# A change to a kernel

A Trainium2 kernel in raw Bass. Each change is traced through the code before it is run; then its result is given, and at the end why.

## The inputs

From the reference program:

~~~python
D_MODEL = 1024
BATCH = 1
SEQ = 256
DEPTH = 4
N_MIXERS = 3
N_MEM = 256
GRID_W = 64
HEAD_DIM = 64
ROPE_THETA = 10000.0
LN_EPS = 1e-5
RMS_EPS = 1e-6
MASK_VALUE = -1e30
FNET_GROUPS = 4
GQA_Q_HEADS = D_MODEL // HEAD_DIM
GQA_KV_HEADS = GQA_Q_HEADS // 4
Q_BLOCK = 128
DIL_PAIRS = ((128, 1), (512, 4), (2048, 16))
DIL_GROUPS = len(DIL_PAIRS)
DIL_HEADS = D_MODEL // HEAD_DIM
DIL_WIDTH = DIL_GROUPS * DIL_HEADS * HEAD_DIM
MEM_HEADS = 4
MEM_WIDTH = MEM_HEADS * HEAD_DIM
BRANCH_WIDTH = D_MODEL
INNER = BRANCH_WIDTH + MEM_WIDTH
TAIL = INNER + MEM_WIDTH
COLS_A = TAIL
COLS_B = GQA_Q_HEADS * HEAD_DIM + 2 * GQA_KV_HEADS * HEAD_DIM + TAIL
COLS_C = 3 * DIL_WIDTH + TAIL
N_LAYERS_A = (DEPTH + 2) // 3
N_LAYERS_B = (DEPTH + 1) // 3
N_LAYERS_C = DEPTH // 3
DEEPNORM_ALPHA = (2.0 * DEPTH) ** 0.25
DEEPNORM_BETA = (8.0 * DEPTH) ** -0.25
DEPTH_2 = 2
CHUNK = 128
D_MIX = D_MODEL
GMLP_HEADS = 4
GMLP_HEAD_DIM = 64
GMLP_W = GMLP_HEADS * GMLP_HEAD_DIM
SSD_HEADS = 6
def setup_inputs(seed=0):
    out = dict(first_inputs(seed))
    for name, value in second_inputs(seed + 1).items():
        if name != "x":
            out[name + "_2"] = value
    return out
def setup_inputs(seed=0):
    import zlib
    import numpy as np
    out = dict(_drawn_inputs(seed))
    spreads = {}
    factors = {'mem': 2.999,
     'w_mem_kv': 2.778,
     'q_norm_g': 8.0,
     'k_norm_g': 8.0,
     'gmlp_v_norm_g_2': 21.351,
     'gmlp_b_s_2': 8.0,
     'ssd_conv_b_2': 2.865,
     'ssd_norm_g_2': 4.023,
     'mla_q_norm_g_2': 8.0,
     'mla_kv_norm_g_2': 8.0,
     'final_norm_g_2': 22.465,
     'norm_mlp_g_2': 2.864}
    for name, (base, spread) in spreads.items():
        noise = np.random.default_rng([zlib.crc32(name.encode()), seed]).standard_normal(out[name].shape)
        drawn = base * np.exp(spread * noise) if base else spread * noise
        out[name] = __import__('jax').numpy.asarray(drawn.astype(out[name].dtype))
    for name, factor in factors.items():
        out[name] = (out[name] * factor).astype(out[name].dtype)
    return out
~~~

## The kernel

This version passes the check below. Parts that the changes do not touch are left out, as marked.

~~~python
from contextlib import ExitStack
import numpy as np
import concourse.bass as bass
from concourse import mybir
F32 = mybir.dt.float32
F32R = mybir.dt.float32r
I32 = mybir.dt.int32
ACT = mybir.ActivationFunctionType
ALU = mybir.AluOpType
AX = mybir.AxisListType
P = 128
S = 256
NB = S // P
D = 1024
KT = D // P
DH = 64
N_MEM = 256
MASKED = -1e30
BIG = 3.0e38
MEM_HEADS = 4
MEM_W = MEM_HEADS * DH
# ... lines 22 to 25 left out
PROBS = 4
# ... lines 27 to 51 left out
RAW_SLOTS = 3
SPLIT_SLOTS = 3
UNIT = 2048
# ... lines 55 to 109 left out
def build(nc, A, out):
    _, n_kept = constants()
    with ExitStack() as ctx:
        def sb(name, shape, dt=F32):
            return ctx.enter_context(nc.sbuf_tensor(name, shape, dt))
        w_raw = sb("w_raw", [P, RAW_SLOTS, UNIT])
        w_hi = sb("w_hi", [P, SPLIT_SLOTS, UNIT], F32R)
        w_lo = sb("w_lo", [P, SPLIT_SLOTS, UNIT], F32R)
# ... lines 118 to 140 left out
        banks_all = ctx.enter_context(nc.psum_tensor("bank", [P, 8, 512], F32))
        bank = [banks_all[:, i, :] for i in range(8)]
# ... lines 143 to 149 left out
        class Steps:
            def __init__(self, name):
                self.sem = ctx.enter_context(nc.semaphore(name))
                self.order, self.made, self.unit = {}, 0, {}
                every.append(self)
            def at(self, key):
                return self.order.setdefault(key, len(self.order) + 1)
            def after(self, key):
                return self.sem, self.at(key)
            def next(self, key):
                self.made += 1
                assert self.at(key) == self.made, (key, self.at(key), self.made)
                self.unit[key] = len(units) - 1
                return 1
        every = []
        product_done = Steps("product_done")
        act_read = Steps("act_read")
        dve_read = Steps("dve_read")
        tiles_read = Steps("tiles_read")
        tiles_scaled = Steps("tiles_scaled")
        state_read = Steps("state_read")
# ... lines 171 to 176 stand in the diff
        a_exp = Steps("a_exp")
        row_stats = Steps("row_stats")
        row_scales = Steps("row_scales")
        xbc_scaled = Steps("xbc_scaled")
        rows_normal = Steps("rows_normal")
        rows_normal_v = Steps("rows_normal_v")
        h_rounded = Steps("h_rounded")
# ... lines 184 to 217 left out
        state_in = Steps("state_in")
        mixer_out = Steps("mixer_out")
        row_out = Steps("row_out")
        end_scale = Steps("end_scale")
        half_out = Steps("half_out")
        vector_step = Steps("vector_step")
        w_loaded = [ctx.enter_context(nc.semaphore(f"w_loaded{i}")) for i in range(RAW_SLOTS)]
# ... lines 225 to 231 stand in the diff
        ws_loaded = ctx.enter_context(nc.semaphore("ws_loaded"))
        gf_loaded = ctx.enter_context(nc.semaphore("gf_loaded"))
        stored = ctx.enter_context(nc.semaphore("stored"))
        units = []
        unit_done = {}
        open_unit = {}
        down_done = {}
        left = {}
# ... lines 240 to 248 left out
        x_in = view(0, NB, D)
# ... lines 250 to 299 left out
        def tile_place(j):
            return (split_t if j < 2 else masked)[:, j % 2, :]
# ... lines 302 to 326 left out
        def rows_of(w, k0, kts, c0, n):
            return w[k0:k0 + kts * P, c0:c0 + n].rearrange("(k p) n -> p k n", p=P), kts, n
# ... lines 329 to 379 left out
        def _(pe):
            def unit(source):
                u = len(units)
                units.append(source)
                pe.wait_ge(w_split.sem, w_split.at(u))
                slot, (_, kts, n) = u % SPLIT_SLOTS, source
                return u, [w[:, slot, 0:kts * n].rearrange("p (k n) -> p k n", k=kts) for w in (w_hi, w_lo)]
            def mm3(o, lhs, rhs, start, stop):
                nc.tensor.matmul(o, lhs[0], rhs[0], start=start, stop=False)
                nc.tensor.matmul(o, lhs[0], rhs[1], start=False, stop=False)
                return nc.tensor.matmul(o, lhs[1], rhs[0], start=False, stop=stop)
# ... lines 391 to 393 left out
            def rT(k, b=None):
                cols = slice(0, S) if b is None else slice(b * P, (b + 1) * P)
                return r_hi[:, k, cols], r_lo[:, k, cols]
# ... lines 397 to 408 left out
            def feature_major(key, b, source, act, reader=act_read, hidden=None, between=None):
                if b in left:
                    pe.wait_ge(*left[b])
                left[b] = reader.after(key)
                o = bank[b]
                u, w = unit(source)
                _, kts, n = source
                tiles = n // P
                step = kts if hidden is None else 2
                for k0 in range(0, kts, step):
                    if hidden is not None:
                        pe.wait_ge(h_ready.sem, h_ready.at((hidden, k0 // 2)))
                    for m in range(tiles):
                        for k in range(k0, k0 + step):
                            i = mm3(o[:, m * S:(m + 1) * S], [a[:, k, m * P:(m + 1) * P] for a in w], act(k),
                                    k + m == 0, k == kts - 1 and m == tiles - 1)
                    if between is not None and k0 == 0:
                        between()
                i.then_inc(product_done.sem, product_done.next(key))
                unit_done[u] = key
# ... lines 429 to 550 left out
            def residual(L, n, bs=range(NB)):
                for b in bs:
                    if 2 * n + b in left:
                        pe.wait_ge(*left[2 * n + b])
                    if (n, b) == (1, 0):
                        left[2 * n + b] = rows_normal_v.after((L, 0))
                    elif (n, b) == (0, 1) and L == LAYER_NAMES[len(LAYERS) - 1]:
                        left[2 * n + b] = rows_normal_v.after((L, 1))
                    else:
                        left[2 * n + b] = rows_normal.after((L, b, n))
# ... lines 561 to 563 left out
            def out_unit(L, i, n, k0, kts, bs=range(NB), turned=None):
                if bs[0] == 0:
                    open_unit[L, n, k0] = unit(rows_of(A["w_out"][i], k0 * P, kts, n * 512, 512))
                u, w = open_unit[L, n, k0]
                for b in bs:
                    for k in range(kts):
                        if n == 0 and b == 0 and k % 2 == 0:
                            pe.wait_ge(r_ready.sem, r_ready.at((L, (k0 + k) // 2)))
                        m = mm3(bank[2 * n + b][:, :], rT(k0 + k, b), [a[:, k, :] for a in w], False, k0 + k == 7)
# ... lines 573 to 578 left out
                unit_done[u] = (L, "wo", n, NB - 1) if k0 == 4 else ("unit", u)
# ... lines 580 to 583 left out
            for j in range(4):
                transposes(("mem", "t", j), 4 + j,
                           [mem_in[:, b, k * P:(k + 1) * P] for k in (2 * j, 2 * j + 1) for b in range(NB)], r_ready)
            pe.wait_ge(rows_a_loaded, 16 * ROW_A_DMAS)
            left[0] = act_read.after(("cols", "a"))
            nc.tensor.transpose(bank[0][:, 0:N_COL_A], rows_a, ident[0:N_COL_A, 0:N_COL_A])\
                .then_inc(product_done.sem, product_done.next(("cols", "a")))
            for _ in range(6):
# ... lines 592 to 598 stand in the diff
            left[5] = act_read.after(("mem", "v"))
            o = bank[5]
            for b in range(NB):
                for k in range(KT):
                    i = mm3(o[:, b * MEM_W:(b + 1) * MEM_W], rT(k, b), [a[:, k, :] for a in w], k == 0, k == KT - 1)
                if b == 0:
                    hidden_from_rows("in", 0)
            i.then_inc(product_done.sem, product_done.next(("mem", "v")))
            unit_done[u] = ("mem", "v")
            for li, (kind, j) in enumerate(LAYERS):
                L = f"{kind}{j}"
                if li == 1:
# ... lines 611 to 613 left out
                    left[2] = act_read.after(("cols", "b"))
                    nc.tensor.transpose(bank[2][:, 0:N_COL_B], rows_b, ident[0:N_COL_B, 0:N_COL_B])\
                        .then_inc(product_done.sem, product_done.next(("cols", "b")))
                if kind == "a":
                    w = A["w_in_a"][j]
                    def spectrum():
# ... lines 620 to 622 left out
                        for g, b in [(g, b) for g in range(4) for b in range(NB)] if j == 0 else [(g, b) for b in range(NB) for g in range(4)]:
# ... lines 624 to 626 left out
                            left[n_b] = (spectrum_read if b == 0 else dve_read).after((L, "f1", g, b))
                            if j == 1:
                                pe.wait_ge(h_ready.sem, h_ready.at((L, b, g)))
                            for k in range(2):
                                i = mm3(bank[n_b][:, 0:2 * HALF], hT(2 * g + k, b), (dft_hi[:, k, :], dft_lo[:, k, :]), k == 0, k == 1)
# ... lines 632 to 1030 left out
            for l in range(2):
# ... lines 1032 to 1196 left out
                def mix_out(n, kh, bs=range(NB), ks=range(4)):
                    first = (n, kh, ks[0]) == (0, 0, 2) or (n, kh, ks[0]) == (1, 0, 0)
# ... lines 1199 to 1278 left out
                def up(e):
                    for u in range(2):
# ... lines 1281 to 1285 left out
                        at, w = unit(rows_of(A["mlp_w1_2"][l], 0, KT, (2 * e + u) * 256, 256))
                        step = 2 if e + u == 0 else KT
                        for k0 in range(0, KT, step):
                            if e + u == 0:
                                pe.wait_ge(h_ready.sem, h_ready.at(((L, "mlp"), k0 // 2)))
                            for m in range(2):
                                o = bank[2 * u + m]
                                for k in range(k0, k0 + step):
                                    hi, lo = [a[:, k, m * P:(m + 1) * P] for a in w]
                                    nc.tensor.matmul(o, hi, h_both[:, k, :, :].rearrange("p a s -> p (a s)"), start=k == 0, stop=False)
                                    i = nc.tensor.matmul(o[:, 0:S], lo, h_hi[:, k, :], start=False, stop=k == KT - 1)
# ... lines 1297 to 1299 left out
                        unit_done[at] = key
                def down(e):
                    for u in range(2):
                        pe.wait_ge(r_ready.sem, r_ready.at((L, "up", e, u)))
                    for n in range(2):
                        token_major([(L, "dn", n, b) for b in range(NB)], [4 + 2 * n, 5 + 2 * n],
                                    [rows_of(A["mlp_w2_2"][l], e * 512, 4, n * 512, 512)],
                                    lambda k, b: rT(4 * (e % 2) + k, b), reader=dve_read, opened=e == 0, closed=e == 7,
                                    midway=(lambda: stream_tiles(("d1", "mix"), ("d0", "dn"), 0)) if (l, e, n) == (0, 7, 1) else None)
                    down_done[L, e] = unit_done[len(units) - 1]
# ... lines 1310 to 1314 left out
        N_UNITS = len(units)
        @block.sync
        def _(sp):
            def load_unit(u):
                source, kts, n = units[u]
                dst = w_raw[:, u % RAW_SLOTS, 0:kts * n].rearrange("p (k n) -> p k n", k=kts)
                if len(source.shape) == 3:
                    sp.dma_start(dst, source).then_inc(w_loaded[u % RAW_SLOTS], 16)
                else:
                    for part in range(2):
                        sp.dma_start(dst[:, :, part * n // 2:(part + 1) * n // 2], source[:, :, part, :]).then_inc(w_loaded[u % RAW_SLOTS], 16)
# ... lines 1326 to 1336 stand in the diff
            late = CONST_AT["axial_cos"][0]
            sp.dma_start(const[:, P:late], A["const"][:, P:late]).then_inc(consts_loaded, 16)
            for u in range(RAW_SLOTS, N_UNITS):
                sp.wait_ge(w_split.sem, w_split.at(u - RAW_SLOTS))
                load_unit(u)
                if u == RAW_SLOTS + 1:
                    at = 0
                    for nm in ("norm_mix_g_2", "norm_mlp_g_2", "ssd_conv_w_2", "ssd_conv_b_2", "mla_q_norm_g_2", "mla_kv_norm_g_2",
                               "ssd_norm_g_2", "gmlp_b_s_2"):
                        a = A[nm]
                        flat = a.rearrange("l n -> (l n)") if len(a.shape) == 2 else a.rearrange("l k n -> (l k n)")
                        n = flat.shape[0] // P
                        sp.dma_start(rows_b[at:at + n, :], flat.rearrange("(k p) -> k p", p=P)).then_inc(rows_b_loaded, 16)
                        at += n
                    at = 0
                    for nm in ("q_norm_g", "k_norm_g", "gmlp_v_norm_g_2", "ssd_dt_bias_2", "ssd_a_log_2", "ssd_d_2"):
                        flat = A[nm].rearrange("l n -> (l n)")
                        n = flat.shape[0]
                        sp.dma_start(row[:, at:at + n], flat.partition_broadcast(P)).then_inc(rows_b_loaded, 16)
                        at += n
                if u == 2 * RAW_SLOTS:
                    sp.dma_start(const[:, late:], A["const"][:, late:n_kept]).then_inc(tables_loaded, 16)
                for l, key in enumerate((("c0", "wo", 1, 1), ("d0", "wst"))):
                    if u == product_done.unit[key] + RAW_SLOTS + 1:
                        sp.wait_ge(product_done.sem, product_done.at(key))
                        sp.dma_start(ws_raw, A["gmlp_w_s_2"][l].rearrange("h t s -> t h s")).then_inc(ws_loaded, 16)
            sp.wait_ge(product_done.sem, product_done.at(("d1", "co", 1)))
            sp.dma_start(gf, A["final_norm_g_2"].partition_broadcast(P)).then_inc(gf_loaded, 16)
            sp.wait_ge(row_out.sem, row_out.at(0))
            sp.dma_start(out[0, 0:P, :], z[:, 0, :]).then_inc(stored, 16)
            sp.wait_ge(half_out.sem, half_out.at(1))
            sp.dma_start(out[0, P:S, 0:512], z[:, 1, 0:512]).then_inc(stored, 16)
            sp.wait_ge(row_out.sem, row_out.at(1))
            sp.dma_start(out[0, P:S, 512:], z[:, 1, 512:]).then_inc(stored, 16)
            sp.wait_ge(stored, 16 * 3)
        @block.gpsimd
        def _(pool):
            at = 0
            for a in (A["ln_in_g"], A["ln_in_b"], A["ln_g"], A["ln_b"]):
# ... lines 1376 to 1380 left out
        def _(act):
            def round_unit(u):
                _, kts, n = units[u]
                act.wait_ge(w_loaded[u % RAW_SLOTS], 16 * sum(len(units[n][0].shape) - 2 for n in range(u % RAW_SLOTS, u + 1, RAW_SLOTS)))
                if u >= SPLIT_SLOTS:
                    act.wait_ge(product_done.sem, product_done.at(unit_done[u - SPLIT_SLOTS]))
                nc.scalar.activation(w_hi[:, u % SPLIT_SLOTS, 0:kts * n], w_raw[:, u % RAW_SLOTS, 0:kts * n], ACT.Copy).then_inc(w_rounded.sem, w_rounded.next(u))
# ... lines 1388 to 1390 left out
            def evac(key, dst, src, func=ACT.Copy, scale=1.0, bias=0.0, ahead=SPLIT_SLOTS):
# ... lines 1392 to 1394 left out
                nc.scalar.activation(dst, src, func, scale=scale, **args).then_inc(act_read.sem, act_read.next(key))
# ... lines 1396 to 1404 left out
            def half_hi(nxt, b, j, there):
                act.wait_ge(there.sem, there.made if there is tiles_scaled else there.at((L, "zt", b, j)))
                nc.scalar.activation(h_hi[:, 2 * j:2 * j + 2, b * P:(b + 1) * P], tile_slot(j), ACT.Copy).then_inc(h_rounded.sem, h_rounded.next((nxt, b, j)))
            def normal_rows(L, b, n):
                act.wait_ge(row_stats.sem, row_stats.at((L, b)))
                nc.scalar.activation(z[:, b, n * 512:(n + 1) * 512], bank[2 * n + b][:, :], ACT.Identity,
                                     scale=S_(8 + b, 1), bias=S_(10 + b, 1)).then_inc(rows_normal.sem, rows_normal.next((L, b, n)))
            def spectrum(L, j, g):
# ... lines 1413 to 1415 left out
                nc.scalar.activation(spectra[:, 0, g, 0, :, :], o[:, :, 0:P], ACT.Copy)
                nc.scalar.activation(spectra[:, 0, g, 1, :, :], o[:, :, P:0:-1], ACT.Copy).then_inc(spectrum_read.sem, spectrum_read.next((L, "f1", g, 0)))
            def hidden_halves_hi(L, nxt, gain, shift):
                fourier = nxt[0] == "a"
                normal_rows(L, 0, 0)
                for j in (0, 2, 3):
# ... lines 1422 to 1425 left out
                    for m in range(2):
                        k = 2 * j + m
                        ins = nc.scalar.activation(tile_slot(j)[:, m, :], bank[4 + j][:, m * P:(m + 1) * P], ACT.Identity,
                                                   scale=gain[:, k:k + 1], bias=shift[:, k:k + 1])
# ... lines 1430 to 1435 left out
                    normal_rows(L, 1, 0)
                    normal_rows(L, 1, 1)
                for j in range(4):
                    if fourier:
                        for g in ((0, 1), (2,), (3,), ())[j]:
                            spectrum(nxt, 1, g)
                    half_hi(nxt, 1, j, tiles_read)
# ... lines 1443 to 1455 stand in the diff
            evac(("mem", "k"), flat2(mkT[:, :, :]), bank[4][:, :], ahead=0)
            gain, shift = ln_cols(0)
            for j, what in ((1, "scaled"), (0, "hi"), (1, "hi"), (3, "scaled"), (2, "hi"), (3, "hi")):
                if what == "scaled":
# ... lines 1460 to 1466 stand in the diff
                    act.wait_ge(there.sem, there.at(("in", "zt", j)))
                    nc.scalar.activation(h_hi[:, 2 * j:2 * j + 2, :], tile_place(j).rearrange("p (m s) -> p m s", m=2), ACT.Copy).then_inc(h_rounded.sem, h_rounded.next(("a0", j)))
            round_unit(3)
            evac(("mem", "v"), flat2(mv[:, :, :]), bank[5][:, :], ahead=0)
            act.wait_ge(ident_loaded, 16)
            act.wait_ge(consts_loaded, 32)
            nc.scalar.activation(flat2(dft_hi[:, :, :]), const_once, ACT.Copy)
            nc.scalar.activation(ident_r[:], ident, ACT.Copy).then_inc(tables_rounded.sem, tables_rounded.next(0))
            round_weights(("a0", "qm"), 1)
            for li, (kind, j) in enumerate(LAYERS):
# ... lines 1477 to 1479 left out
                if kind == "a":
                    def pair_exp(q):
                        round_weights((L, "s", q, 1), SPLIT_SLOTS - 1)
                        for par in range(2):
                            act.wait_ge(product_done.sem, product_done.at((L, "s", q, par)))
                            act.wait_ge(row_max.sem, row_max.at((L, q, par)))
                            for b in range(NB):
                                n = 4 * (q % 3) + 2 * par + b
                                ins = nc.scalar.activation(b_slot(q, par)[:, b * S:(b + 1) * S], bank[4 + par][:, b * S:(b + 1) * S], ACT.Exp,
                                                           bias=S_(256 + n, 1), accum_out=S_(268 + n, 1))
# ... lines 1490 to 1495 left out
                    def sines(t):
# ... lines 1497 to 1501 left out
                        nc.scalar.activation(sine_sums(t), sums[:, :, N_COS:S], ACT.Copy).then_inc(sines_read.sem, sines_read.next((L, "f2", t)))
# ... lines 1503 to 1524 left out
                elif kind == "b":
# ... lines 1526 to 1538 left out
                    def heads(q):
# ... lines 1540 to 1545 left out
                        if q < len(B_PAIRS):
                            round_weights((L, "s", q, 1), SPLIT_SLOTS - 1)
                            for par in range(2):
# ... lines 1549 to 1552 left out
                                for b in range(NB):
                                    n = 4 * (q % 3) + 2 * par + b
                                    ins = nc.scalar.activation(b_slot(q, par)[:, b * S:(b + 1) * S], bank[4 + par][:, b * S:(b + 1) * S], ACT.Exp,
                                                               bias=S_(256 + n, 1), accum_out=S_(268 + n, 1))
# ... lines 1557 to 1593 left out
                else:
                    def pair_exp(q):
                        kind, _, _ = C_PAIRS[q]
                        round_weights((L, "s", q, 1), 0)
                        for par in range(2):
                            sl, pr = 2 * (q % 2) + par, c_slot(q, par)
                            act.wait_ge(product_done.sem, product_done.at((L, "s", q, par)))
                            if kind == "m":
# ... lines 1602 to 1604 left out
                                for b in range(NB):
                                    ins = nc.scalar.activation(pr[:, b * S:(b + 1) * S], bank[4 + par][:, b * S:(b + 1) * S], ACT.Exp,
                                                               bias=S_(16 + 4 * sl + b, 1), accum_out=S_(32 + 4 * sl + b, 1))
                                    if b == 1:
                                        ins.then_inc(scores_read.sem, scores_read.next((L, "s", q, par)))
                            else:
                                act.wait_ge(dve_read.sem, dve_read.at((L, "s", q, par)))
                                nc.scalar.activation(pr, pr, ACT.Exp, scale=-1.0,
                                                     bias=S_(16 + 4 * sl, 1), accum_out=S_(32 + 4 * sl, 1)).then_inc(exp_done.sem, exp_done.next((L, q, par)))
# ... lines 1614 to 1655 left out
                    def v_section(vh, turned, before):
                        for i in range(6):
                            heads("v", vh, i, turned=(turned, 2) if i == before else None)
                            if i % 2:
                                if (vh, i) == (1, 1):
                                    act.wait_ge(product_done.sem, product_done.at((L, "ao", 1)))
                                for b in range(NB):
# ... lines 1663 to 1665 left out
                                    nc.scalar.activation(cv[:, b, i // 2, :], bank[C_BANK["v", vh, i // 2, b]][:, :], ACT.Copy).then_inc(values_read.sem, values_read.next(key))
# ... lines 1667 to 1670 left out
                    for n, u in enumerate(C_EARLY_GATES):
                        heads("gates", n, turned=(1, 2) if n == 1 else None)
                        if u == "qm":
                            round_weights((L, "qm"), 1)
                            act.wait_ge(product_done.sem, product_done.at((L, "qm")))
                            nc.scalar.activation(flat2(c_qmT), bank[C_BANK["gates", n, 0]][:, :], ACT.Copy, scale=0.125).then_inc(gate_read.sem, gate_read.next((L, "qm")))
# ... lines 1677 to 1701 left out
                else:
# ... lines 1703 to 1705 left out
                    gain, shift = ln_cols(li + 1)
                    def tile_scaled(j):
                        act.wait_ge(product_done.sem, product_done.at((L, "zt", j)))
                        for m in range(2):
                            k, half = 2 * j + m, slice(m * S, (m + 1) * S)
# ... lines 1711 to 1733 left out
            for l in range(2):
# ... lines 1735 to 1758 left out
                def pair_exp(p):
                    for h in (2 * p, 2 * p + 1):
# ... lines 1761 to 1763 left out
                        for b, (c0, c1) in enumerate(((0, P), (P, P + S))):
# ... lines 1765 to 1768 left out
                            nc.scalar.activation(prob[:, h % PROBS, c0:c1], masked[:, h % 2, c0:c1], ACT.Exp, scale=-1.0,
                                                        bias=S_(16 + 4 * (h % PROBS) + b, 1), accum_out=S_(32 + 4 * (h % PROBS) + b, 1)).then_inc(exp_done.sem, exp_done.next((L, h, b)))
# ... lines 1771 to 1803 left out
                for n in range(2):
                    for b in range(NB):
# ... lines 1806 to 1809 left out
                        nc.scalar.activation(kvtok[:, b, n * 384:(n + 1) * 384].rearrange("p (h d) -> p h d", h=3)[:, :, DH:P], o[:, :, DH:P], ACT.Copy).then_inc(act_read.sem, act_read.next(key))
# ... lines 1811 to 1815 left out
                nc.scalar.activation(xs[:, 0, :], bank[XS_BANK[0]][:, 0:SSD_W], ACT.Copy).then_inc(act_read.sem, act_read.next((L, "xs", 0)))
# ... lines 1817 to 1841 left out
                nc.scalar.activation(r_hi[:, 4, :], bank[MIXER_BANK[1]][:, 0:S], ACT.Identity, scale=col("ssd", l)[:, 2:3]).then_inc(split_hi.sem, split_hi.next((L, "bt", 1)))
                head_tiles(2)
                pair_exp(0)
                act.wait_ge(product_done.sem, product_done.at((L, "at")))
                nc.scalar.activation(flat2(r_hi[:, 0:2, :]), bank[GATING_BANK][:, :], ACT.Copy).then_inc(split_hi.sem, split_hi.next((L, "at")))
# ... lines 1847 to 1852 left out
                nc.scalar.activation(flat2(r_hi[:, 5:7, :]), bank[HEAD_BANK[0]][:, :], ACT.Copy).then_inc(split_hi.sem, split_hi.next((L, "co", 0)))
# ... lines 1854 to 1856 left out
                nc.scalar.activation(r_hi[:, 7, :], bank[HEAD_BANK[1]][:, 0:S], ACT.Copy).then_inc(split_hi.sem, split_hi.next((L, "co", 1)))
# ... lines 1858 to 1861 left out
                for e in range(8):
# ... lines 1863 to 1866 left out
                    for u in range(2):
# ... lines 1868 to 1873 left out
                        nc.scalar.activation(low, up_sums(e, u, 1), ACT.Copy).then_inc(up_low.sem, up_low.next(key))
# ... lines 1875 to 1878 left out
                        nc.scalar.activation(flat2(r_hi[:, t0:t0 + 2, :]), split_t[:, u, :], ACT.Copy).then_inc(square_hi.sem, square_hi.next(key))
# ... lines 1880 to 1887 left out
            nc.scalar.activation(z[:, 1, 0:512], z[:, 1, 0:512], ACT.Copy, scale=S_(9, 1)).then_inc(half_out.sem, half_out.next(1))
        @block.vector
        def _(dve):
            v = nc.vector
            def weights(key, ahead=SPLIT_SLOTS - 1):
                for u in range(w_split.made, min(N_UNITS, product_done.unit[key] + 1 + ahead)):
                    _, kts, n = units[u]
                    s, m = u % SPLIT_SLOTS, kts * n
                    dve.wait_ge(w_rounded.sem, w_rounded.at(u))
                    v.tensor_tensor(w_lo[:, s, 0:m], w_raw[:, u % RAW_SLOTS, 0:m], w_hi[:, s, 0:m].bitcast(F32), ALU.subtract)\
                        .then_inc(w_split.sem, w_split.next(u))
            def product(key, ahead=SPLIT_SLOTS - 1):
                weights(key, ahead)
# ... lines 1901 to 1910 left out
            MUL, ADD, SUB = ALU.mult, ALU.add, ALU.subtract
            def rsqrt(y, a, t):
                ts(y.bitcast(I32), a.bitcast(I32), 1, None, ALU.logical_shift_right)
                ts(y.bitcast(I32), y.bitcast(I32), -1.0, float(0x5F3759DF), MUL, ADD)
                for n in range(3):
                    tt(t, y, y, MUL)
                    stt(t, a, -0.5, t, MUL, MUL)
                    stt(y, t, 1.5, y, ADD, MUL)
            def flat2(a):
                return a.rearrange("p a b -> p (a b)")
            def split(hi, lo, value):
                link(v.tensor_copy(hi, value))
                return v.tensor_tensor(lo, value, hi.bitcast(F32), SUB)
            def first_tiles():
                gain, shift = ln_cols(0)
                for j in (0, 2):
# ... lines 1927 to 1933 stand in the diff
                    there = tiles_scaled if j % 2 else tiles_read
                    dve.wait_ge(there.sem, there.at(("in", "zt", j)))
                    dve.wait_ge(h_rounded.sem, h_rounded.at(("a0", j)))
                    v.tensor_tensor(h_lo[:, pair, :], tile_place(j).rearrange("p (m s) -> p m s", m=2), h_hi[:, pair, :].bitcast(F32), SUB).then_inc(h_ready.sem, h_ready.next(("a0", j)))
                dve.wait_ge(h_ready.sem, h_ready.made)
            def tile_slot(j):
                return split_t[:, j // 2, j % 2 * 256:j % 2 * 256 + 256].rearrange("p (m s) -> p m s", m=2)
            def hidden_halves(L, nxt, gain, shift):
                def half_lo(b, j):
                    pair, cols = slice(2 * j, 2 * j + 2), slice(b * P, (b + 1) * P)
                    dve.wait_ge(h_rounded.sem, h_rounded.at((nxt, b, j)))
                    v.tensor_tensor(h_lo[:, pair, cols], tile_slot(j), h_hi[:, pair, cols].bitcast(F32), SUB).then_inc(h_ready.sem, h_ready.next((nxt, b, j)))
                def scaled(b, j):
                    product((L, "zt", b, j), 1)
                    for m in range(2):
                        k = 2 * j + m
                        ins = v.tensor_scalar(tile_slot(j)[:, m, :], bank[turn_bank(nxt, b, j)][:, m * P:(m + 1) * P], gain[:, k:k + 1], shift[:, k:k + 1], MUL, ADD)
# ... lines 1951 to 1955 left out
                v.tensor_scalar(z[:, 0, 512:], bank[2][:, :], S_(152, 1), S_(8, 1), SUB, MUL).then_inc(rows_normal_v.sem, rows_normal_v.next((L, 0)))
# ... lines 1957 to 1964 left out
                weights((L, "zt", 1, 0), 1)
# ... lines 1966 to 1992 left out
            def normal_half(L, src):
                v.tensor_scalar(z[:, 1, 0:512], src, S_(154, 1), S_(9, 1), SUB, MUL).then_inc(rows_normal_v.sem, rows_normal_v.next(L))
            def gated(L, j, key, src, parts=range(3), ahead=SPLIT_SLOTS - 1):
                t, pair = split_t[:, 0, :], slice(2 * j, 2 * j + 2)
                for part in parts:
# ... lines 1998 to 2003 left out
                    else:
                        dve.wait_ge(gated_hi.sem, gated_hi.at((L, j)))
                        v.tensor_tensor(flat2(r_lo[:, pair, :]), t, flat2(r_hi[:, pair, :]).bitcast(F32), SUB).then_inc(r_ready.sem, r_ready.next((L, j)))
                        dve.wait_ge(r_ready.sem, r_ready.made)
            def gated_tokens(L, j, key, src):
# ... lines 2009 to 2016 left out
                for p0, p1, m0, m1 in MIRRORED:
                    n, of = p1 - p0, at - len(SELF_MIRROR)
                    v.tensor_tensor(both[:, :, p0:p1], sums[:, :, at:at + n], sines[:, :, of:of + n], ADD)
                    ins = v.tensor_tensor(both[:, :, m1 - 1:m0 - 1:-1], sums[:, :, at:at + n], sines[:, :, of:of + n], SUB)
# ... lines 2021 to 2038 left out
                            tt(o4[:, :, r, :], s4[:, :, r, :], g4[:, :, 1 - r, :], MUL)
            def normalise(i, parts):
                n = len(parts)
                link(v.reciprocal(S_(52 + 2 * (i % PROBS), n), S_(32 + 4 * (i % PROBS), n)))
                return S_(52 + 2 * (i % PROBS), n)
            for j in range(4):
# ... lines 2045 to 2053 stand in the diff
                    weights(("mem", "v"), 0)
                row_norm("in", b)
            normal_half("in", x_in[:, 1, 0:512])
            weights(("a0", "qm"), 0)
            dve.wait_ge(act_read.sem, act_read.at(("cols", "a")))
            first_tiles()
            weights(("a0", "qm"))
            dve.wait_ge(consts_loaded, 32)
            dve.wait_ge(tables_rounded.sem, tables_rounded.at(0))
            v.tensor_tensor(flat2(dft_lo[:, :, :]), const_once, flat2(dft_hi[:, :, :]).bitcast(F32), SUB).then_inc(tables_split.sem, tables_split.next("lo"))
            for li, (kind, j) in enumerate(LAYERS):
                L = f"{kind}{j}"
                if kind == "a":
# ... lines 2067 to 2071 left out
                    if j == 1:
                        weights((L, "qm"), 1)
# ... lines 2074 to 2085 left out
                    weights((L, "gate", 0))
                    if j == 0:
                        rope_gains()
                    for of in (0, 1, 4, 2, 3):
                        key = (L, "mo") if of == 4 else (L, "f2", of)
                        weights(key, SPLIT_SLOTS if of == 3 else SPLIT_SLOTS - 1)
# ... lines 2092 to 2096 left out
                elif kind == "b":
# ... lines 2098 to 2120 left out
                    def rope_q(half, b):
                        s3, rb = rope(b, half * 512, 8, 0, b_sq[:, b, :], 8 + 16 * half + 8 * b)
                        v.tensor_tensor(s3, s3, rb, MUL).then_inc(roped.sem, roped.next((L, "q", half, b)))
# ... lines 2124 to 2181 left out
                else:
# ... lines 2183 to 2211 left out
                    def pair_max(q):
                        kind, _, b = C_PAIRS[q]
                        for par in range(2):
# ... lines 2215 to 2219 left out
                            else:
                                if q >= 2:
                                    product((L, "t", q - 2, par), 0)
                                v.tensor_tensor_reduce(out=c_slot(q, par), in0=bank[4 + par][:, :], in1=mask[:, b, :], scale=-1.0,
                                                       scalar=BIG, op0=ADD, op1=ALU.min, accum_out=S_(16 + 4 * sl, 1)).then_inc(dve_read.sem, dve_read.next((L, "s", q, par)))
# ... lines 2225 to 2281 left out
                else:
# ... lines 2283 to 2286 left out
                    v.tensor_scalar(z[:, 0, 512:], bank[2][:, :], S_(152, 1), S_(8, 1), SUB, MUL).then_inc(rows_normal_v.sem, rows_normal_v.next((L, 0)))
# ... lines 2288 to 2291 left out
                    v.tensor_scalar(z[:, 1, 0:512], bank[1][:, :], S_(154, 1), S_(9, 1), SUB, MUL).then_inc(rows_normal_v.sem, rows_normal_v.next((L, 1)))
                    dve.wait_ge(act_read.sem, act_read.at(("cols", "b")))
                    gain, shift = ln_cols(li + 1)
                    for j in (0, 2):
                        product((L, "zt", j), 1)
                        for m in range(2):
                            k, half = 2 * j + m, slice(m * S, (m + 1) * S)
# ... lines 2299 to 2321 left out
            for l in range(2):
# ... lines 2323 to 2395 left out
                def cumulated():
# ... lines 2397 to 2400 left out
                    v.tensor_tensor(S_(124, 6), cum[:, 12:18], cum[:, 0:6], SUB).then_inc(steps_in.sem, steps_in.next((L, "end")))
# ... lines 2402 to 2459 left out
                def state_rows():
                    t3 = split_t[:, 0, 0:SSD_W]
                    for c in range(NB):
                        product((L, "yd", c), 1)
                        v.tensor_tensor(y_b[:, c, :], y_b[:, c, :], bank[YD_BANK[c]][:, 0:SSD_W], ADD).then_inc(state_read.sem, state_read.next((L, "yd", c)))
# ... lines 2465 to 2497 left out
                def split_lo(key, dst, src, hi, flow, gain=None):
                    dve.wait_ge(split_hi.sem, split_hi.at(key))
                    if gain is None:
                        v.tensor_tensor(dst, src, hi.bitcast(F32), SUB).then_inc(flow.sem, flow.next(key))
# ... lines 2502 to 2506 left out
                def pair_max(p):
                    for h in (2 * p, 2 * p + 1):
                        product((L, "s", h), 0)
                        o = bank[MLA_SCORE_BANK[h]]
                        for b, (c0, c1) in enumerate(((0, P), (P, P + S))):
# ... lines 2512 to 2515 left out
                            ins = v.tensor_tensor_reduce(out=masked[:, h % 2, c0:c1], in0=o[:, c0:c1], in1=K("causal")[:, c0:c1] if b == 0 else K("causal")[:, P:P + S],
                                                      scale=-1.0, scalar=BIG, op0=ADD, op1=ALU.min, accum_out=S_(16 + 4 * (h % PROBS) + b, 1))
# ... lines 2518 to 2618 left out
                for e in range(8):
# ... lines 2620 to 2623 left out
                    for u in range(2):
# ... lines 2625 to 2636 left out
                        v.tensor_tensor(flat2(r_lo[:, t0:t0 + 2, :]), f, flat2(r_hi[:, t0:t0 + 2, :]).bitcast(F32), SUB).then_inc(r_ready.sem, r_ready.next(key))
# ... lines 2638 to 2670 left out
~~~

## The check

Each version is built for the chip and then run in the instruction-level simulator with its race detector on. The run must end, and the outputs must be finite and agree with the reference within bounds. A version can fail by a data race, a semaphore race, a deadlock, NaN or inf, wrong values, a read of memory that it has not written, or a refusal by the build. The simulator fills memory that was never written with NaN and refuses most reads of bytes that still belong to an earlier tile. The race detector takes semaphore waits and drains, with what follows from them, as order. Queue order serves between TensorE's matmuls and transposes, except in the row-tile case below; on another engine it does not order a compute instruction's write after an earlier compute instruction's read, whatever the distance. It also counts as data races, when nothing orders them, two engines on one PSUM bank and 32-partition quadrant, reads included; two matmuls from different row tiles of one tiling mode into one bank and quadrant; and two Pool instructions in which different Q7 cores both read or both write the same 16 partitions, the cores being counted from each operand's start partition. A wait on an engine's compute instruction covers its earlier compute instructions. Most reads of SBUF or PSUM bytes last written under another tensor's name are refused, padding included.

## Change 1, to the kernel above

~~~diff
--- before.py
+++ after.py
@@ -171,6 +171,8 @@
         gating_read = Steps("gating_read")
         out_read = Steps("out_read")
         w_rounded = Steps("w_rounded")
+        first_rounded = Steps("first_rounded")
+        first_split = Steps("first_split")
         w_split = Steps("w_split")
         tables_rounded = Steps("tables_rounded")
         tables_split = Steps("tables_split")
@@ -225,7 +227,7 @@
         ident_loaded = ctx.enter_context(nc.semaphore("ident_loaded"))
         consts_loaded = ctx.enter_context(nc.semaphore("consts_loaded"))
         tables_loaded = ctx.enter_context(nc.semaphore("tables_loaded"))
-        x_loaded = ctx.enter_context(nc.semaphore("x_loaded"))
+        x_loaded = [ctx.enter_context(nc.semaphore(f"x_loaded{b}")) for b in range(NB)]
         mem_loaded = ctx.enter_context(nc.semaphore("mem_loaded"))
         rows_a_loaded = ctx.enter_context(nc.semaphore("rows_a_loaded"))
         rows_b_loaded = ctx.enter_context(nc.semaphore("rows_b_loaded"))
@@ -592,7 +594,20 @@
                 nc.tensor.matmul(bank[3][:, :], ident, mem_in[:, 0, 0:512], start=True, stop=True)
             for j in range(4):
                 pe.wait_ge(r_ready.sem, r_ready.at(("mem", "t", j)))
-            feature_major(("mem", "k"), 4, rows_of(A["w_mem_kv"], 0, KT, 0, MEM_W), rT)
+            pe.wait_ge(*left[4])
+            left[4] = act_read.after(("mem", "k"))
+            units.append(rows_of(A["w_mem_kv"], 0, KT, 0, MEM_W))
+            first = [w[:, 0, 0:KT * MEM_W].rearrange("p (k n) -> p k n", k=KT) for w in (w_hi, w_lo)]
+            for kh in range(2):
+                if kh == 0:
+                    pe.wait_ge(first_split.sem, first_split.at(0))
+                else:
+                    pe.wait_ge(w_split.sem, w_split.at(0))
+                for m in range(2):
+                    for k in range(4 * kh, 4 * kh + 4):
+                        i = mm3(bank[4][:, m * S:(m + 1) * S], [a[:, k, m * P:(m + 1) * P] for a in first], rT(k), k + m == 0, k == KT - 1 and m == 1)
+            i.then_inc(product_done.sem, product_done.next(("mem", "k")))
+            unit_done[0] = ("mem", "k")
             u, w = unit(rows_of(A["w_mem_kv"], 0, KT, MEM_W, MEM_W))
             if 5 in left:
                 pe.wait_ge(*left[5])
@@ -1326,11 +1341,8 @@
             sp.dma_start(const[:, 0:P], A["const"][:, 0:P]).then_inc(ident_loaded, 16)
             sp.dma_start(mem_in, A["mem"][0].rearrange("(b p) d -> p b d", p=P)).then_inc(mem_loaded, 16)
             load_unit(0)
-            xv = A["x"][0].rearrange("(c b a) d -> a b c d", a=4, b=4)
-            for a in range(4):
-                for b in range(4):
-                    p0 = (a % 2) * 64 + b * 16
-                    sp.dma_start(x_in[p0:p0 + 16, a // 2, :], xv[a, b]).then_inc(x_loaded, 16)
+            for b in range(NB):
+                sp.dma_start(x_in[:, b, :], A["x"][0, b * P:(b + 1) * P, :]).then_inc(x_loaded[b], 16)
             load_unit(1)
             load_unit(2)
             sp.dma_start(const_once, A["const"][:, n_kept:]).then_inc(consts_loaded, 16)
@@ -1443,13 +1455,15 @@
             for j in range(4):
                 act.wait_ge(product_done.sem, product_done.at(("mem", "t", j)))
                 nc.scalar.activation(flat2(r_hi[:, 2 * j:2 * j + 2, :]), bank[4 + j][:, :], ACT.Copy).then_inc(split_hi.sem, split_hi.next(("mem", j)))
-            round_unit(0)
+            act.wait_ge(w_loaded[0], 16)
+            nc.scalar.activation(w_hi[:, 0, 0:UNIT // 2], w_raw[:, 0, 0:UNIT // 2], ACT.Copy).then_inc(first_rounded.sem, first_rounded.next(0))
+            nc.scalar.activation(w_hi[:, 0, UNIT // 2:], w_raw[:, 0, UNIT // 2:], ACT.Copy).then_inc(w_rounded.sem, w_rounded.next(0))
             evac(("cols", "a"), col_a[:], bank[0][:, 0:N_COL_A], ahead=0)
             round_unit(1)
-            act.wait_ge(x_loaded, 256)
             for b, n in BY_SCALAR:
                 if b == 1:
                     round_unit(2)
+                act.wait_ge(x_loaded[b], 16)
                 act.wait_ge(row_stats.sem, row_stats.at(("in", b)))
                 nc.scalar.activation(z[:, b, n * 512:(n + 1) * 512], x_in[:, b, n * 512:(n + 1) * 512], ACT.Identity,
                                      scale=S_(8 + b, 1), bias=S_(10 + b, 1)).then_inc(rows_normal.sem, rows_normal.next(("in", b, n)))
@@ -1460,7 +1474,7 @@
                     act.wait_ge(product_done.sem, product_done.at(("in", "zt", j)))
                     for m in range(2):
                         k, half = 2 * j + m, slice(m * S, (m + 1) * S)
-                        ins = nc.scalar.activation(tile_place(j)[:, half], bank[j][:, half], ACT.Identity, scale=gain[:, k:k + 1], bias=shift[:, k:k + 1])
+                        ins = nc.scalar.activation(tile_place(j)[:, half].rearrange("p (a b c) -> p a b c", a=4, b=4), bank[j][:, half].rearrange("p (c b a) -> p a b c", a=4, b=4), ACT.Identity, scale=gain[:, k:k + 1], bias=shift[:, k:k + 1])
                     ins.then_inc(tiles_scaled.sem, tiles_scaled.next(("in", "zt", j)))
                 else:
                     there = tiles_scaled if j % 2 else tiles_read
@@ -1927,7 +1941,7 @@
                     product(("in", "zt", j), 1)
                     for m in range(2):
                         k, half = 2 * j + m, slice(m * S, (m + 1) * S)
-                        ins = v.tensor_scalar(tile_place(j)[:, half], bank[j][:, half], gain[:, k:k + 1], shift[:, k:k + 1], MUL, ADD)
+                        ins = v.tensor_scalar(tile_place(j)[:, half].rearrange("p (a b c) -> p a b c", a=4, b=4), bank[j][:, half].rearrange("p (c b a) -> p a b c", a=4, b=4), gain[:, k:k + 1], shift[:, k:k + 1], MUL, ADD)
                     ins.then_inc(tiles_read.sem, tiles_read.next(("in", "zt", j)))
                 for j in range(4):
                     pair = slice(2 * j, 2 * j + 2)
@@ -2045,9 +2059,12 @@
                 dve.wait_ge(split_hi.sem, split_hi.at(("mem", j)))
                 v.tensor_tensor(flat2(r_lo[:, 2 * j:2 * j + 2, :]), bank[4 + j][:, :], flat2(r_hi[:, 2 * j:2 * j + 2, :]).bitcast(F32), SUB)\
                     .then_inc(r_ready.sem, r_ready.next(("mem", "t", j)))
-            weights(("mem", "k"), 0)
-            dve.wait_ge(x_loaded, 256)
+            dve.wait_ge(first_rounded.sem, first_rounded.at(0))
+            v.tensor_tensor(w_lo[:, 0, 0:UNIT // 2], w_raw[:, 0, 0:UNIT // 2], w_hi[:, 0, 0:UNIT // 2].bitcast(F32), SUB).then_inc(first_split.sem, first_split.next(0))
+            dve.wait_ge(w_rounded.sem, w_rounded.at(0))
+            v.tensor_tensor(w_lo[:, 0, UNIT // 2:], w_raw[:, 0, UNIT // 2:], w_hi[:, 0, UNIT // 2:].bitcast(F32), SUB).then_inc(w_split.sem, w_split.next(0))
             for b in range(NB):
+                dve.wait_ge(x_loaded[b], 16)
                 for n in range(2):
                     link(v.bn_stats(S_(128 + 12 * b + 6 * n, 6), x_in[:, b, n * 512:(n + 1) * 512]))
                 if b == 1:
~~~

### Trace

1. The hunks in order.
 - Steps: two new semaphores, `first_rounded` and `first_split`.
 - `x_loaded` becomes a list of two semaphores.
 - PE: `feature_major(("mem", "k"), 4, ...)` is opened up into two halves over k, touching bank 4, `w_hi`/`w_lo` slot 0, `units`, `unit_done` and `left[4]`.
 - SP: sixteen permuting loads of x become two loads of 128 rows.
 - ACT: `round_unit(0)` becomes two half copies; the x wait moves into the `BY_SCALAR` loop; the odd-j tile scaling gets a token permutation.
 - DVE `first_tiles`: the same permutation for j = 0, 2.
 - DVE start: `weights(("mem", "k"), 0)` becomes two half subtractions; the x wait moves inside the loop over b.

2. Semaphore numbering. `at` gives the next number at first mention. The PE block runs first. For `w_split`, the old first mention was in `unit`, for u = 0. Now it is `pe.wait_ge(w_split.sem, w_split.at(0))` at kh = 1, before `unit` mentions 1. So `at(0)` = 1 and `at(1)` = 2. DVE's `w_split.next(0)` makes made = 1, which agrees. `first_split.at(0)` = 1 with one `next(0)`; `first_rounded` likewise; `w_rounded.next(0)` makes 1. The asserts hold.

3. Unit bookkeeping. Is the new unit still number 0? `units.append(...)` stands where the old call appended, and the old order had `load_unit(0)` and `round_unit(0)` for it. `product_done.next(("mem", "k"))` then records unit = 1 - 1 = 0, and `unit_done[0] = ("mem", "k")` is set. The following `unit` gives u = 1. On DVE, `weights(("mem", "v"), 0)` runs `range(w_split.made, ...)` = range(1, 2): unit 1 only, so unit 0 is not split twice. `round_unit(3)` waits on `unit_done[0]`, which exists.

4. Shapes of the halves. kts * n = 8 * 256 = 2048 = UNIT, laid out `(k n)`. Elements 0:1024 are k = 0..3 and 1024:2048 are k = 4..7. kh = 0 reads k 0..3 and kh = 1 reads k 4..7. Each half matches its copy and its subtraction exactly.

5. Ordering of the halves. ACT waits `w_loaded[0]` ≥ 16; the source has a 3-D shape, so there is one DMA, incremented by 16, and 16 means all of it has landed. Can unit 3's load add to that count early? SP waits `w_split.at(0)` before `load_unit(3)`, which follows DVE's second half. DVE waits `first_rounded` 1, subtracts 0:1024, increments `first_split`; waits `w_rounded` 1, subtracts the rest, increments `w_split`. PE at kh = 0 waits `first_split`, which implies ACT's first half. At that time ACT and DVE may be writing 1024:2048, which are different bytes. At kh = 1 the `w_split` wait covers both earlier writers. SP's reload of `w_raw` slot 0 follows DVE's last read, which itself follows both ACT reads. No race here.

6. Bank 4. Who held it? The mem transposes with reader `r_ready`; PE waits for all four `r_ready` keys just before, and DVE had waited for `split_hi`, so both readers are finished. `pe.wait_ge(*left[4])` needs the entry; the body of `transposes` is left out, but its reader argument `r_ready` is what such an entry is made from, and the removed `feature_major` consulted the same entry. The new `left[4]` is `act_read.after(("mem", "k"))`, as `feature_major` set by default, and `evac(("mem", "k"), ...)` meets it.

7. Accumulation flags. Trip order: kh 0: m 0 k 0..3, m 1 k 0..3; kh 1: m 0 k 4..7, m 1 k 4..7. `k + m == 0` is true once, at the first matmul. That start clears the bank's written-bits (the Trainium skill, PSUM: a zero region is the whole 2 KiB bank on the written quadrants). Columns 256:512 at m = 1, k = 0 then find clear bits and overwrite. No second start occurs, so m = 0's partial sums survive the interleaving. Stop falls on k = 7, m = 1, the last. The sums are the same up to the order between the two column halves.

8. The x loads. Old placement: position a*64 + b*16 + c held token c*16 + b*4 + a, from p0 = (a % 2)*64 + b*16 and block a // 2. New: `x_in[:, b, :]` holds tokens b*128 + p in natural order. Each `x_loaded[b]` receives exactly one DMA, so ≥ 16 is complete. DVE waits for it before `bn_stats` of block b, and `normal_half("in", x_in[:, 1, 0:512])` comes after block 1's wait. ACT waits before each `z` write. Row statistics are per row, so they stay paired with their rows.

9. The permutation. The "in" transposes give bank j columns m*256 + token, with blocks in order as in the mem list `for k in ... for b in range(NB)` (their body is left out). Source view `p (c b a) -> p a b c`, a = b = 4, c = 16: strides 1, 4, 16. Destination `p (a b c)`: strides 64, 16, 1. Try a = 1, b = 2, c = 3: source 48 + 8 + 1 = 57, destination 64 + 32 + 3 = 99. Old: position 99 held token 3*16 + 2*4 + 1 = 57. They agree. All j are covered: ACT does 1 and 3, DVE does 0 and 2. The later reads of `tile_place(j)` as `p (m s)` see the same layout as before.

10. Legality of the operands. Partition plus three free dims, 4-byte fp32, PSUM read by ACT or DVE at element alignment, written to SBUF. The Trainium skill, SBUF, gives operands a 4-D layout whose later dims are element steps along the partition, so this fits. Strides in these PSUM reads only cost time.

11. Does any reader of `z` rely on the old row order? `z` for "in" is now natural while `h` is permuted. If the residual added `z` rows directly, values would be wrong. The body of `residual` (lines 561 to 563) is left out. The printed lines show `z` written with only a per-row `scale` and `bias`, while the gain and shift of `ln_cols(0)` are applied only to the feature-major tiles. A residual needs the gained value, and `ident_r` is made in F32R, the dtype of `h_hi` and `h_lo`. This points to a residual built from `h`, which is still permuted as before. The suspicion is weakened rather than closed by a printed line.

12. Deadlock. DVE's first half needs ACT's first half, which needs only `w_loaded[0]` after the mem rounding. ACT then does `evac(("cols", "a"))`, `round_unit(1)`, and waits for x and `row_stats`. DVE's `weights(("mem", "v"), 0)` at b = 1 needs `round_unit(1)`, already issued ahead of ACT's x wait. `round_unit(2)` depends on a load only. SP waits for nothing before the x loads. No cycle forms.

13. Weighing. Every count, wait and index traced agrees. The riskiest new accesses are PE's read of the first weight half while the second is being written, closed by `pe.wait_ge(first_split.sem, first_split.at(0))` and disjoint bytes, and the permuted tiles, closed by the 57-to-99 check. The remaining doubt is a hidden reader of `z` in row order, which would give wrong values. The forecast is a pass.

Verdict before the run: it passes the check (chance of passing: 87 in 100).

### Result

The version passed the check.

## Why change 1 passed

A near version failed with a semaphore race:

~~~text
SemaphoreRace: DVE (I-10753) waits for semaphore $167 x_loaded >= 16, which can be met by SP (I-8259) (incremented it to 16) and also by SP (I-8260) (incremented it to 32): on hardware the wait may pass after either.
~~~

From that version to this one:

~~~diff
--- before.py
+++ after.py
@@ -228,5 +228,5 @@
         consts_loaded = ctx.enter_context(nc.semaphore("consts_loaded"))
         tables_loaded = ctx.enter_context(nc.semaphore("tables_loaded"))
-        x_loaded = ctx.enter_context(nc.semaphore("x_loaded"))
+        x_loaded = [ctx.enter_context(nc.semaphore(f"x_loaded{b}")) for b in range(NB)]
         mem_loaded = ctx.enter_context(nc.semaphore("mem_loaded"))
         rows_a_loaded = ctx.enter_context(nc.semaphore("rows_a_loaded"))
@@ -1343,5 +1343,5 @@
             load_unit(0)
             for b in range(NB):
-                sp.dma_start(x_in[:, b, :], A["x"][0, b * P:(b + 1) * P, :]).then_inc(x_loaded, 16)
+                sp.dma_start(x_in[:, b, :], A["x"][0, b * P:(b + 1) * P, :]).then_inc(x_loaded[b], 16)
             load_unit(1)
             load_unit(2)
@@ -1464,5 +1464,5 @@
                 if b == 1:
                     round_unit(2)
-                act.wait_ge(x_loaded, 16 * (b + 1))
+                act.wait_ge(x_loaded[b], 16)
                 act.wait_ge(row_stats.sem, row_stats.at(("in", b)))
                 nc.scalar.activation(z[:, b, n * 512:(n + 1) * 512], x_in[:, b, n * 512:(n + 1) * 512], ACT.Identity,
@@ -2065,5 +2065,5 @@
             v.tensor_tensor(w_lo[:, 0, UNIT // 2:], w_raw[:, 0, UNIT // 2:], w_hi[:, 0, UNIT // 2:].bitcast(F32), SUB).then_inc(w_split.sem, w_split.next(0))
             for b in range(NB):
-                dve.wait_ge(x_loaded, 16 * (b + 1))
+                dve.wait_ge(x_loaded[b], 16)
                 for n in range(2):
                     link(v.bn_stats(S_(128 + 12 * b + 6 * n, 6), x_in[:, b, n * 512:(n + 1) * 512]))
~~~

The likeliest break was the pair of x loads. SP issues both with no wait between them, and DVE and ACT consume block 0 before block 1 is needed. The near version put both on one `x_loaded` and waited for `16 * (b + 1)`. Its message names DVE I-10753 waiting for ≥ 16, which SP's I-8259 (to 16) or I-8260 (to 32) can meet.

The rule is in the message and in the Trainium skill's DMA page: a DMA's engines finish independently, so two DMAs in flight must not share a semaphore on which one of them alone is awaited, because the later one's increments can fill the earlier one's count. `bn_stats` could then read rows of block 0 that have not landed. On a chip that is a real hazard (not run).

Here `.then_inc(x_loaded[b], 16)` gives each semaphore one DMA, so `dve.wait_ge(x_loaded[b], 16)` and `act.wait_ge(x_loaded[b], 16)` can be met only by all of block b. The kernel before the change shared one semaphore among sixteen loads but waited for 256, their whole total, which no subset reaches.

The split weight unit holds too: `first_split` covers k 0 to 3, `w_split` covers k 4 to 7, and the only start is at `k + m == 0`.

The trace in hindsight. Step 8 decided it: "Each `x_loaded[b]` receives exactly one DMA" is the fact that the near version lacked, though step 13 ranked other accesses as riskier. The recount agrees: 8 * 256 = 2048, `range(1, 2)` for the second unit, and token 48 + 8 + 1 = 57 at position 64 + 32 + 3 = 99.

Step 6 rested on the unseen body of `transposes` for the `left[4]` entry, step 9 on the unseen code of the "in" transposes (`hidden_from_rows`) for the column order, and step 11 on the left-out lines of `residual` and the unprinted declarations of `ident_r`, `h_hi` and `h_lo`. The pass settles that `left[4]` exists and that no hidden reader of `z` gives wrong values in this check.

To carry over. When a wait for all of several DMAs is turned into waits for single ones that are in flight together, check that every increment of its semaphore that a partial wait does not count is ordered after that wait or after the increments that it counts; without that order, a threshold on a shared count does not say which DMA landed.
